# A change to a kernel

A Trainium2 kernel in Tile for eight cores. Each change is traced through the code before it is run; then its result is given, and at the end why.

## The inputs

From the reference program:

~~~python
D_MODEL = 1024
BATCH = 1
SEQ = 128
DEPTH = 2
DEC_BATCH = 1
DEC_SEQ = 1024
PAST_LEN = 128
GRID_W = 64
HEAD_DIM = 64
N_ATT_HEADS = 4
ATT_WIDTH = N_ATT_HEADS * 2 * HEAD_DIM
N_FOURIER_GROUPS = 4
FOURIER_GROUP_DIM = 64
FOURIER_WIDTH = N_FOURIER_GROUPS * FOURIER_GROUP_DIM
N_GMLP_HEADS = 4
GMLP_HEAD_DIM = 64
GMLP_WIDTH = N_GMLP_HEADS * GMLP_HEAD_DIM
CHUNK = 128
MIX_WIDTH = ATT_WIDTH + FOURIER_WIDTH + GMLP_WIDTH
IN_WIDTH = 4 * ATT_WIDTH + 2 * FOURIER_WIDTH + 3 * GMLP_WIDTH
ROPE_THETA = 10000.0
DEEPNORM_ALPHA = (2.0 * DEPTH) ** 0.25
DEEPNORM_BETA = (8.0 * DEPTH) ** -0.25
LN_EPS = 1e-5
RMS_EPS = 1e-5
BLOCK_Q = 128
kernel_name = 'hybrid_diffattn_fnet_gmlp_flow_step'
_drawn_inputs = setup_float32
def setup_float32(seed: int = 0) -> dict:
    key = jax.random.key(0)
    ks = jax.random.split(key, 20)
    f32 = jnp.float32
    def nrm(k, shape, s):
        return jax.random.normal(k, shape, f32) * s
    return {
        'x_prompt': nrm(ks[0], (BATCH, SEQ, D_MODEL), 1.0),
        'x_sample': nrm(ks[1], (DEC_BATCH, DEC_SEQ, D_MODEL), 1.0),
        'c': nrm(ks[2], (DEC_BATCH, D_MODEL), 1.0),
        'cache_k': nrm(ks[3], (DEC_BATCH, DEPTH, N_ATT_HEADS, PAST_LEN, 2 * HEAD_DIM), 1.0),
        'cache_v': nrm(ks[4], (DEC_BATCH, DEPTH, N_ATT_HEADS, PAST_LEN, 2 * HEAD_DIM), 1.0),
        'c_ctx': nrm(ks[5], (D_MODEL,), 1.0),
        'w_ada': nrm(ks[6], (DEPTH, D_MODEL, 3 * D_MODEL), D_MODEL ** -0.5),
        'b_ada': nrm(ks[7], (DEPTH, 3 * D_MODEL), 0.02),
        'w_in': nrm(ks[8], (DEPTH, D_MODEL, IN_WIDTH), D_MODEL ** -0.5),
        'w_out': nrm(ks[9], (DEPTH, MIX_WIDTH, D_MODEL), DEEPNORM_BETA * MIX_WIDTH ** -0.5),
        'lam_q1': nrm(ks[10], (DEPTH, HEAD_DIM), 0.1),
        'lam_k1': nrm(ks[11], (DEPTH, HEAD_DIM), 0.1),
        'lam_q2': nrm(ks[12], (DEPTH, HEAD_DIM), 0.1),
        'lam_k2': nrm(ks[13], (DEPTH, HEAD_DIM), 0.1),
        'subln_w': 1.0 + nrm(ks[14], (DEPTH, 2 * HEAD_DIM), 0.02),
        'fourier_w': nrm(ks[15], (DEPTH, N_FOURIER_GROUPS, FOURIER_GROUP_DIM, FOURIER_GROUP_DIM), FOURIER_GROUP_DIM ** -0.5),
        'gmlp_ws': nrm(ks[16], (DEPTH, N_GMLP_HEADS, CHUNK, CHUNK), CHUNK ** -0.5),
        'gmlp_bs': nrm(ks[17], (DEPTH, N_GMLP_HEADS, CHUNK), 0.02),
        'ln_g': 1.0 + nrm(ks[18], (DEPTH, D_MODEL), 0.02),
        'ln_b': nrm(ks[19], (DEPTH, D_MODEL), 0.02),
    }
def setup_float32(seed=0):
    import zlib
    import numpy as np
    out = dict(_drawn_inputs(seed))
    spreads = {}
    factors = {'cache_k': 6.319,
     'cache_v': 5.984,
     'lam_q1': 8.0,
     'lam_k1': 8.0,
     'lam_q2': 5.034,
     'lam_k2': 4.164,
     'subln_w': 8.0,
     'gmlp_bs': 8.0}
    for name, (base, spread) in spreads.items():
        noise = np.random.default_rng([zlib.crc32(name.encode()), seed]).standard_normal(out[name].shape)
        drawn = base * np.exp(spread * noise) if base else spread * noise
        out[name] = __import__('jax').numpy.asarray(drawn.astype(out[name].dtype))
    for name, factor in factors.items():
        out[name] = (out[name] * factor).astype(out[name].dtype)
    return out
def setup_inputs():
    return {k: jnp.asarray(v).astype(jnp.bfloat16) for k, v in setup_float32(0).items()}
~~~

## The kernel

This version passes the check below. Parts that the changes do not touch are left out, as marked.

~~~python
import math
import numpy as np
import ml_dtypes
import concourse.bass as bass
from concourse import mybir
BF = mybir.dt.bfloat16
F32 = mybir.dt.float32
I32 = mybir.dt.int32
ALU = mybir.AluOpType
ACTF = mybir.ActivationFunctionType
AX = mybir.AxisListType
G8 = [list(range(8))]
SH = ("core_a", "core_b", "hbm")
R = 144
ALPHA = 4.0 ** 0.25
EPS = 1e-5
def input_shard_spec():
    return {
        "x_prompt": (None, SH, None),
        "x_sample": (None, SH, None),
        "w_ada": (None, None, SH),
        "b_ada": (None, SH),
    }
def _consts():
    bf = ml_dtypes.bfloat16
    common = np.zeros((128, 512), np.float64)
    common[:, 0:128] = np.eye(128)
    k = np.arange(128)
    common[k, 128 + (k ^ 16)] = 1.0
    c = np.arange(64)
    ang = 2 * np.pi * ((c[:, None] * c[None, :]) % 64) / 64
    for g in range(2):
        common[g * 64:(g + 1) * 64, 256 + g * 64:256 + (g + 1) * 64] = np.cos(ang) / 8
        common[g * 64:(g + 1) * 64, 384 + g * 64:384 + (g + 1) * 64] = np.sin(ang) / 8
    per = np.zeros((8, 128, 288 + 2048), np.float64)
    inv = 10000.0 ** (-np.arange(16) / 16)
    p = np.arange(128)
    for r in range(8):
        n = r * 128 + np.arange(128)
        d = p % 64
        pos = np.where((d < 32)[:, None], (n // 64)[None, :], (n % 64)[None, :]).astype(np.float64)
        a = pos * inv[d % 16][:, None]
        sign = np.where((d % 32) < 16, -1.0, 1.0)[:, None]
        per[r, :, 0:128] = np.cos(a)
        per[r, :, 128:256] = np.sin(a) * sign
        nc_ = r * 16 + np.arange(16)
        ac = 2 * np.pi * ((p[:, None] * nc_[None, :]) % 128) / 128
        per[r, :, 256:272] = np.cos(ac) / math.sqrt(128)
        per[r, :, 272:288] = -np.sin(ac) / math.sqrt(128)
        for j in range(8):
            l = j * 128 + p
            al = 2 * np.pi * ((l[:, None] * n[None, :]) % 1024) / 1024
            per[r, :, 288 + j * 256:288 + j * 256 + 128] = np.cos(al) / 32
            per[r, :, 288 + j * 256 + 128:288 + (j + 1) * 256] = -np.sin(al) / 32
    return common.astype(bf), per.astype(bf)
def op(bank=None, after=(), since=None, cols=None, **alts):
    if "P" in alts and cols is None:
        cols = alts["P"] * 2400.0
    return bank, after, since, alts, cols
class Streams:
    LAT = 0.17
    TICK = 3.4133
    GROUPS = {"S0": ("S00", "S01", "S02"), "S1": ("S10", "S11", "S12")}
    def __init__(self, make):
        self.make = make
        self.reset()
    def reset(self, phase=0.0, prio={}):
        self.t = dict.fromkeys("PAVG", 0.0)
        self.ev = {}
        self.streams = []
        self.cur = 0.0
        self.owner = {}
        self.prio = prio
        self.phase = phase
        self.cols = {-1: 3100.0, -2: 3100.0}
        self.bank = dict.fromkeys(("z0", "z1") + self.GROUPS["S0"] + self.GROUPS["S1"], 0.0)
    def speed(self, t):
        k = int((t + self.phase) // self.TICK)
        if self.cols.get(k - 1, 0.0) < 3100.0:
            return 0.5
        return 0.8125 if self.cols.get(k - 2, 0.0) >= 3100.0 else 1.0
    def count(self, b, d, n):
        k = int((b + self.phase) // self.TICK)
        while n > 0:
            f = min(1.0, ((k + 1) * self.TICK - self.phase - b) / d) if d > 0 else 1.0
            self.cols[k] = self.cols.get(k, 0.0) + n * f
            n -= n * f
            d -= (k + 1) * self.TICK - self.phase - b
            b = (k + 1) * self.TICK - self.phase
            k += 1
            if d <= 1e-9:
                break
    def spawn(self, gen, name):
        r = next(gen, None)
        if r is not None:
            self.streams.append([gen, self.prio.get(name, 0.0), self.cur, r, name])
    def done(self, name):
        self.ev[name] = self.cur
    def free(self, tile):
        for k in self.owner.pop(id(tile))[0]:
            self.bank[k] = self.cur
    def start(self, ready, after, since):
        ts = [self.ev.get(a) if not isinstance(a, float) else a for a in after]
        return None if None in ts else max([ready if since is None else since] + ts)
    def find(self, kind, t0):
        if kind == "S":
            c = [(max(self.bank[k] for k in ks), ks) for ks in self.GROUPS.values() if all(self.bank[k] is not None for k in ks)]
            return min(c, default=None)
        c = [(max(self.bank[k], t0), (k,)) for k in ("z0", "z1") if self.bank[k] is not None]
        want = [self.start(r[2], r[3][1], r[3][2]) for r in self.streams if r[3][0] == "S"]
        if all(w is None or w > t0 + 2.5 for w in want):
            c += [(max(t, t0), (k,)) for k, t in self.bank.items() if k[0] == "S" and t is not None]
        return min(c, default=None)
    def run(self):
        while self.streams:
            best = None
            for i, (g, prio, ready, (kind, after, since, alts, cols), name) in enumerate(self.streams):
# ... lines 118 to 126 left out
                for e, d in alts.items():
                    b = max(t0, self.t[e])
                    key = (b + prio + (d if len(alts) > 1 else 0.0), prio, i)
                    if best is None or key < best[0]:
                        best = (key, i, e, b, d, ks)
# ... lines 132 to 140 left out
            self.cur = end
            st[2] = end if since is None else max(st[2], end)
            r = e
            if ks:
                r = self.make(ks[0][:2] if len(ks) == 3 else ks[0])
                for k in ks:
                    self.bank[k] = None
# ... lines 148 to 152 left out
def kernel(tc, ins, outs):
    nc = tc.nc
    V, S, T, P, Y = nc.vector, nc.scalar, nc.tensor, nc.gpsimd, nc.sync
# ... lines 156 to 158 left out
    with tc.sbuf_pool(name="w", bufs=1) as W, tc.sbuf_pool(name="a", bufs=1) as A, \
            tc.sbuf_pool(name="t", bufs=1) as B, tc.psum_pool(name="ps", bufs=2) as PS:
        pz = [PS.tile([128, 512], F32, tag="z%d" % i, name="z%d" % i, bufs=1) for i in range(2)]
        pS = [PS.tile([128, 1536], F32, tag="S%d" % i, name="S%d" % i, bufs=1) for i in range(2)]
        turn = [0, 0]
        def bank(tag):
            k = int(tag[1])
            if tag[0] == "z":
                return pz[k][:]
            return pS[k][:] if len(tag) == 2 else pS[k][:, 512 * int(tag[2]):512 * int(tag[2]) + 512]
        def shaped(a, shape, dt=F32):
            n = math.prod(shape[1:])
            a = (a if dt == F32 else a.bitcast(dt))[0:shape[0], 0:n]
            if len(shape) == 3:
                return a.rearrange("p (a b) -> p a b", a=shape[1])
            if len(shape) == 4:
                return a.rearrange("p (a b c) -> p a b c", a=shape[1], b=shape[2])
            return a
        def zt(shape=None, dt=F32):
            turn[0] ^= 1
            return shaped(bank("z%d" % turn[0]), shape or [128, 512], dt)
        def st():
            turn[1] ^= 1
            return bank("S%d" % turn[1])
        Q = Streams(bank)
        ET = mybir.EngineType
        with tc.manual_schedule(engines={ET.PE, ET.Activation, ET.DVE, ET.SP}):
            DEPTH = 3
            chain = []
            def dep(a, b, why):
                tc.add_manual_dep(a.ins, b.ins.name, mybir.DependencyInfo(mybir.DependencyClass.Sync, mybir.DependencyReason.DATA), reason=why)
            def ld(out, in_, after=None):
                i = Y.dma_start(out=out, in_=in_)
                if len(chain) >= DEPTH:
                    dep(i, chain[-DEPTH], "bounded load queue")
                if after is not None:
                    dep(i, after, "load order")
                chain.append(i)
            vr = A.tile([22, 128], BF, name="vr")
# ... lines 198 to 201 left out
            com = W.tile([128, 512], BF, name="com")
            Y.dma_start(out=com[:], in_=d_common[:, :])
            wada = [W.tile([128, 8, 384], BF, name=f"wada{l}", tag="wada") for l in range(2)]
            def load_wada(l, raw=False):
                (Y.dma_start if raw else ld)(out=wada[l][:], in_=ins["w_ada"][l].rearrange("(k p) c -> p k c", p=128))
            xr = B.tile([128, 1024], BF, name="xr", tag="xr", bufs=2)
            xc0 = A.tile([16, 1024], BF, name="xc0")
            Y.dma_start(out=xc0[:], in_=ins["x_prompt"][0])
            Y.dma_start(out=xr[:], in_=ins["x_sample"][0])
            load_wada(0, True)
            win = [{}, {}]
            def load_win(l, name, c0, n, after=None):
                if name in "kvqg" and len(name) == 1:
                    pair = "kv" if name in "kv" else "qg"
                    if pair not in win[l]:
                        win[l][pair] = W.tile([128, 8, 1024], BF, name=f"w{pair}{l}", tag=f"w{pair}")
                    o = 512 * pair.index(name)
                    t = win[l][pair][:, :, o:o + 512]
                else:
                    t = W.tile([128, 8, n], BF, name=f"w{name}{l}", tag=f"w{name}")[:]
# ... lines 222 to 225 left out
            def load_wout(l):
                t = W.tile([128, 8, 1024], BF, name=f"wout{l}", tag="wout")
                src = ins["w_out"][l].rearrange("(k p) c -> p k c", p=128)
                for k in (4, 6, 0, 2):
                    ld(t[:, k:k + 2, :], src[:, k:k + 2, :])
                win[l]["out"] = t
            load_win(0, "k", 512, 512)
            pid = Y.partition_id()
            per = W.tile([128, 288 + 2048], BF, name="per")
            per_src = d_per[bass.ds(pid, 1), :, :].rearrange("a p c -> (a p) c")
            ident = com[:, 0:128]
            perm = com[:, 128:256]
            cosT = per[:, 0:128]
            sinT = per[:, 128:256]
            onesk = W.tile([128, 128], BF, name="onesk")
            V.memset(onesk[:], 1.0 / 1024)
            ones1 = W.tile([128, 128], BF, name="ones1")
            V.memset(ones1[:], 1.0)
            epsT = W.tile([128, 1], F32, name="epsT")
            V.memset(epsT[:], EPS)
            def warm(n):
                z = zt()
                for _ in range(n):
                    T.matmul(z[:], onesk[:], wz[:], start=True, stop=True)
            wz = W.tile([128, 512], BF, name="wz")
            V.memset(wz[:], 0.0)
            warm(8)
            def rsqrt(out, v, eps):
                S.activation(out, v, ACTF.Ln, bias=eps)
                S.activation(out, out, ACTF.Exp, scale=-0.5)
            def rstd_rows(src, name):
                p = src.shape[0]
                bs = B.tile([p, 2, 6], F32, tag=name + "_b", name=name + "b")
                for i in range(2):
                    V.bn_stats(bs[:, i, :], src[:, 512 * i:512 * i + 512])
                mv = B.tile([p, 2], F32, tag=name + "_m", name=name + "m")
                V.bn_aggr(mv[:], bs[:].rearrange("p a b -> p (a b)"))
                rs = B.tile([p, 1], F32, tag=name + "_r", name=name + "_r")
                rsqrt(rs[:], mv[:, 1:2], epsT[0:p, 0:1])
                return mv[:, 0:1], rs[:, 0:1]
            def norm_rows(src, st=None):
                m, rs = st or rstd_rows(src, "ln" + str(src.shape[0]))
                n = B.tile([src.shape[0], 1024], BF, tag="nrm" + str(src.shape[0]), name="nrm")
                V.tensor_scalar(n[:], src, m, rs, ALU.subtract, ALU.mult)
                return n
            def bl(t, n):
                return t.unsqueeze(2).to_broadcast([t.shape[0], t.shape[1], n])
            def bm(t, n):
                return t.unsqueeze(1).to_broadcast([t.shape[0], n, t.shape[1]])
            def norm_cols(src, out):
                sq = B.tile([128, 8, 16], BF, tag="csq", name="csq")
                hi = B.tile([128, 8, 16], BF, tag="chi", name="chi")
# ... lines 278 to 285 left out
                m = B.tile([128, 2, 16], F32, tag="cm", name="cm")
                S.copy(m[:], ps[:])
                yield
                v_ = B.tile([128, 16], F32, tag="cv_", name="cv_")
                P.tensor_tensor(v_[:], m[:, 0, :], m[:, 0, :], ALU.mult)
                P.tensor_tensor(v_[:], m[:, 1, :], v_[:], ALU.subtract)
                rs = B.tile([128, 16], F32, tag="crs", name="crs")
                rsqrt(rs[:], v_[:], epsT[:, 0:1])
                yield
                t = B.tile([128, 8, 16], F32, tag="ct", name="ct")
# ... lines 296 to 301 left out
            cT = A.tile([128, 22], F32, name="cT")
            V.tensor_copy(cT[:], cT_ps[:])
            ce = A.tile([128, 16], F32, name="ce")
            S.activation(ce[:], cT[:, 0:16], ACTF.Exp, scale=-1.0)
            st128 = rstd_rows(xr[:], "ln128")
            V.tensor_scalar(ce[:], ce[:], 1e30, 1.0, ALU.min, ALU.add)
            V.reciprocal(ce[:], ce[:])
            sc = A.tile([128, 2, 8], BF, name="sc")
            V.tensor_mul(sc[:].rearrange("p a b -> p (a b)"), cT[:, 0:16], ce[:])
            def mod_mine(l):
                mp = zt([128, 3, 2])
                for t in range(3):
                    for k in range(8):
                        T.matmul(mp[:, t, :], wada[l][:, k, t * 128:(t + 1) * 128], sc[:, :, k], start=(k == 0), stop=(k == 7))
                mm = A.tile([128, 3, 2], F32, name=f"mm{l}")
                return mm, V.tensor_add(mm[:], mp[:], cT[:, 16 + 3 * l:19 + 3 * l].unsqueeze(2).to_broadcast([128, 3, 2]))
            def gather(dst, src, stream, pattern="R p f -> S p R f"):
                with tc.collective(replica_groups=G8, shared_outs=[dst], sems=1, stream=stream) as cc:
                    (recv,) = cc.sems
                    cc.remote_dma_broadcast_einops(dst, src, remote_sem=recv, repeat=pattern)
                    cc.wait_inc(recv, 16, acquire=[dst])
            modg = [A.tile([128, 8, 6], F32, name=f"modg{l}") for l in range(2)]
            n16 = norm_rows(xc0[:], st16)
            nrm = norm_rows(xr[:], st128)
            m0, m0i = mod_mine(0)
            gather(modg[0][:], m0[:].rearrange("p a b -> p (a b)"), "m")
            xcp = zt([128, 8, 16], BF)
            for k in range(8):
                T.transpose(xcp[:, k, :], xc0[:, k * 128:(k + 1) * 128], ident[0:16, 0:16])
            xc = B.tile([128, 8, 16], F32, tag="xc", name="xc", bufs=2)
            S.copy(xc[:], xcp[:])
            xcn_ = zt([128, 8, 16], BF)
            for k in range(8):
                T.transpose(xcn_[:, k, :], n16[:, k * 128:(k + 1) * 128], ident[0:16, 0:16])
            nc0 = B.tile([128, 8, 16], F32, tag="ct", name="ct")
            V.tensor_copy(nc0[:], xcn_[:])
            warm(6)
            ld(per[:, 0:288], per_src[:, 0:288], m0i)
            load_win(0, "v", 1024, 512, after=m0i)
            load_win(0, "q", 0, 512)
            v2 = A.tile([34, 128], BF, name="v2")
            P.dma_start(out=v2[0:16, :], in_=ins["ln_g"][:, :].rearrange("l (a b) -> (l a) b", b=128))
            P.dma_start(out=v2[16:32, :], in_=ins["ln_b"][:, :].rearrange("l (a b) -> (l a) b", b=128))
            P.dma_start(out=v2[32:34, :], in_=ins["subln_w"][:, :])
            lamt = A.tile([2, 4, 64], BF, name="lamt")
            for i, n in enumerate(["lam_q1", "lam_k1", "lam_q2", "lam_k2"]):
                P.dma_start(out=lamt[:, i, :], in_=ins[n][:, :])
            ck = A.tile([128, 2, 4, 128], BF, name="ck")
            cv = W.tile([128, 2, 4, 128], BF, name="cv")
            gw = A.tile([128, 2, 4, 128], BF, name="gw")
            wf = A.tile([128, 2, 2, 128], BF, name="wf")
            V.memset(wf[:], 0.0)
            bsT = W.tile([128, 2, 2, R], BF, name="bsT")
            bsf = A.tile([128, 2, 2, 128], BF, name="bsf")
            def load_cache(l):
                ld(out=ck[:, l], in_=ins["cache_k"][0, l].rearrange("h k d -> k h d"))
                ld(out=cv[:, l], in_=ins["cache_v"][0, l].rearrange("h k d -> k h d"))
            load_cache(0)
            def load_small(l):
                ld(out=gw[:, l], in_=ins["gmlp_ws"][l].rearrange("h p q -> p h q"))
                for half in range(2):
                    ld(
                        out=wf[half * 64:half * 64 + 64, l, :, half * 64:half * 64 + 64],
                        in_=ins["fourier_w"][l].rearrange("(p h) m e -> h m p e", h=2)[half])
                    ld(
                        out=bsf[half * 64:half * 64 + 64, l, :, :],
                        in_=ins["gmlp_bs"][l].rearrange("(p h) q -> h p q", h=2)[half].unsqueeze(0).to_broadcast([64, 2, 128]))
            def load_lnp(l):
                g_ = W.tile([128, 1024], BF, name=f"gR{l}", tag="gR")
                b_ = W.tile([128, 1024], BF, name=f"bR{l}", tag="bR")
                ld(out=g_[:], in_=ins["ln_g"][l:l + 1, :].to_broadcast([128, 1024]))
                ld(out=b_[:], in_=ins["ln_b"][l:l + 1, :].to_broadcast([128, 1024]))
                return g_, b_
            RL = (("f", 2048), ("m", 2816), ("gf", 2304), ("u", 2560), ("gm", 3072))
            def params_phases():
                v2p = zt([128, 34], BF)
                T.transpose(v2p[:], v2[:], ident[0:34, 0:34])
                V.tensor_copy(v2T[:], v2p[:])
                ones2 = A.tile([2, 128], F32, name="ones2")
                V.memset(ones2[:], 1.0)
                lp = A.tile([2, 2, 64], F32, name="lp")
                V.tensor_mul(lp[:], lamt[:, 0::2, :], lamt[:, 1::2, :])
                ls = A.tile([2, 2], F32, name="ls")
                V.reduce_sum(ls[:], lp[:], axis=AX.X)
                S.activation(ls[:], ls[:], ACTF.Exp)
                yield
                nl = A.tile([2, 1], F32, name="nl")
                V.tensor_sub(nl[:], ls[:, 1:2], ls[:, 0:1])
                i2 = A.tile([2, 2], F32, name="i2")
                V.tensor_scalar_mul(i2[:], ident[0:2, 0:2], nl[:, 0:1])
                yield
                nlp = zt([128, 2])
                T.matmul(nlp[:], ones2[:], i2[:], start=True, stop=True)
                for l in range(2):
                    V.tensor_scalar_add(nlam[:, l:l + 1], nlp[:, l:l + 1], -lam_init[l])
                    V.tensor_scalar_mul(idL[:, l, :], ident, nlam[:, l:l + 1])
                    V.tensor_scalar_mul(subs[:, l:l + 1], v2T[:, 32 + l:33 + l], (1.0 - lam_init[l]) * math.sqrt(128.0))
            v2T = A.tile([128, 34], F32, name="v2T")
            nlam = W.tile([128, 2], F32, name="nlam")
            subs = W.tile([128, 2], F32, name="subs")
            lam_init = [0.8 - 0.6 * math.exp(-0.3 * l) for l in range(2)]
            ckT = W.tile([128, 2, 4, 128], BF, name="ckT")
            wsT = W.tile([128, 2, 4, 128], BF, name="wsT")
            wsTo = W.tile([128, 2, 4, 16], BF, name="wsTo")
            cw = W.tile([128, 2, 2, 2, 128], BF, name="cw")
            pidp = S.partition_id()
            TIMES = [dict(kall=0., vall=1.5, fall=9.5, per=11., small=15.3, wout=21.5, wada1=26., ck1=32., wgf=0., wu=0., wgm=4.5, wg=8.2),
                     dict(kall=0., vall=3., fall=6.5, per=0., small=0., wout=0., wgf=0., wu=0., wgm=0., wg=0.)]
            PRIO = [dict(context=-2.41, context_kv=-2.04, flip0=-2.57, flip1=-2.36, flip2=-2.39, flip3=-2.17, fourier=-2.39, gate0=-2.39, gate2=-1.75, gate4=-2.36, gate6=-2.06, gateNone=-2.58, gate_row=-2.39, gmlp=-2.39, keep_warm=0.25, params_b=-2.39, prep_keys=-1.56, prep_next=0.0, scores0=-2.75, scores1=-2.39, scores2=-2.39, scores3=-2.1, split_rows=-2.39, tail=-2.31, values0=-2.34, values1=-2.39, values2=-2.39, values3=-2.39),
                    dict(context=-0.48, context_kv=-0.41, flip0=-1.15, flip1=-0.48, flip2=-1.18, flip3=-0.39, fourier=-0.48, gate0=-0.23, gate2=-0.48, gate4=-0.48, gate6=-0.48, gateNone=0.0, gate_row=-0.34, gmlp=-0.48, keep_warm=0.6, params_b=-0.81, scores0=-0.62, scores1=-0.48, scores2=-0.48, scores3=-0.48, split_rows=-0.49, tail=-0.47, values0=-0.48, values1=-0.6, values2=-0.48, values3=-0.63)]
            def trans4(src, dst, copy=None):
                pp = zt([128, 4, 128], BF)
                for h in range(4):
                    T.transpose(pp[:, h, :], src[:, h, :], ident)
                (copy or V.tensor_copy)(dst, pp[:])
            qcp = W.tile([128, 4, 32], BF, name="qcp")
            V.memset(qcp[:], 0.0)
            idL = W.tile([128, 2, 128], BF, name="idL")
            qp = W.tile([128, 2, 4, 128], BF, name="qp")
            V.memset(qp[:], 0.0)
            for l in range(2):
                w = win[l]
                lat = l == 1
                mg = modg[l][:].rearrange("p r (j m) -> p (r j) m", m=2)
                s1 = B.tile([128, 8, 2], F32, tag="s1", name="s1")
                V.tensor_scalar_add(s1[:], mg[:, 8:16, :], 1.0)
                hT = B.tile([128, 8, R], BF, tag="hT", name="hT")
                V.tensor_mul(nc0[:], nc0[:], bl(s1[:, :, 1], 16))
                V.tensor_add(hT[:, :, 128:R], nc0[:], bl(mg[:, 0:8, 1], 16))
                npb = [zt([128, 4, 128], BF) for _ in range(2)]
                for k in range(8):
                    T.transpose(npb[k % 2][:, k // 2, :], nrm[:, k * 128:(k + 1) * 128], ident)
                for k in range(8):
                    src = npb[k % 2][:, k // 2, :]
                    if k % 2 == 0:
                        V.tensor_scalar(hT[:, k, 0:128], src, s1[:, k, 0:1], mg[:, k, 0:1], ALU.mult, ALU.add)
                    else:
                        S.activation(hT[:, k, 0:128], src, ACTF.Identity, bias=mg[:, k, 0:1], scale=s1[:, k, 0:1])
                def proj(ps_ap, wt, col):
                    for k in range(8):
                        T.matmul(ps_ap, wt[:, k, col:col + 128], hT[:, k, :], start=(k == 0), stop=(k == 7))
                def rowproj(ps_ap, wt, c0, n):
                    for k in range(8):
                        T.matmul(ps_ap, hT[:, k, 0:128], wt[:, k, c0:c0 + n], start=(k == 0), stop=(k == 7))
                def ctxproj(ps_ap, wt, col):
                    for k in range(8):
                        T.matmul(ps_ap, wt[:, k, col:col + 128], hT[:, k, 128:R], start=(k == 0), stop=(k == 7))
                def two(s, i):
                    return s[:, 512 * i:512 * i + 288].rearrange("p (a b) -> p a b", a=2)
                pk = B.tile([128, 576], BF, tag="pk", name="pk")
                pp = params_phases() if l == 0 else iter(())
                s = st()
                for h in range(4):
                    proj(two(s, h // 2)[:, h % 2, :], w["k"], h * 128)
                ksb = B.tile([128, 4, R], BF, tag="ksb", name="ksb")
                t1 = B.tile([128, 4, 128], BF, tag="rk1", name="rk1")
                t2 = B.tile([128, 4, 128], BF, tag="rk2", name="rk2")
                for i in range(2):
                    S.copy(ksb[:, 2 * i:2 * i + 2, :], two(s, i))
                sw = [zt([128, 2, 128]) for _ in range(2)]
                for i in range(2):
                    sl = slice(2 * i, 2 * i + 2)
                    T.matmul(sw[i][:], perm, ksb[:, sl, 0:128], start=True, stop=True)
                    V.tensor_mul(t1[:, sl], ksb[:, sl, 0:128], bm(cosT, 2))
                    V.tensor_mul(t2[:, sl], sw[i][:], bm(sinT, 2))
                    V.tensor_add(pk[:, 256 * i:256 * i + 256].rearrange("p (a b) -> p a b", a=2), t1[:, sl], t2[:, sl])
                S.copy(pk[:, 512:576].rearrange("p (a b) -> p a b", a=4), ksb[:, :, 128:R])
                kall = W.tile([128, 8, 576], BF, name="kall", tag="kall")
                gather(kall[:], pk[:], "k")
                if l == 0:
                    pass
                next(pp, None)
                pv = B.tile([128, 576], BF, tag="pv", name="pv")
                s = st()
                rowproj(s[:, 0:512], w["v"], 0, 512)
                for t in range(4):
                    ctxproj(s[:, 512 + 16 * t:528 + 16 * t], w["v"], t * 128)
                S.copy(pv[:, 0:512], s[:, 0:512])
                V.tensor_copy(pv[:, 512:576], s[:, 512:576])
                vall = W.tile([128, 8, 576], BF, name="vall", tag="vall")
                gather(vall[:], pv[:], "v")
                next(pp, None)
                s = st()
                for h in range(4):
                    proj(two(s, h // 2)[:, h % 2, :], w["q"], h * 128)
                qsb = B.tile([128, 4, R], BF, tag="qsb", name="qsb")
                q1 = B.tile([128, 4, 128], F32, tag="rq1", name="rq1")
                q2 = B.tile([128, 4, 128], F32, tag="rq2", name="rq2")
                for i in range(2):
                    S.activation(qsb[:, 2 * i:2 * i + 2, :], two(s, i), ACTF.Copy, scale=0.125)
                sw = [zt([128, 2, 128]) for _ in range(2)]
                for i in range(2):
                    sl = slice(2 * i, 2 * i + 2)
# ... lines 495 to 520 left out
                pf = B.tile([128, 320], BF, tag="pf", name="pf")
                vm = B.tile([128, 8, 64], BF, tag="vm", name="vm")
# ... lines 523 to 525 left out
                for t in range(4):
                    wt = w["f"] if t < 2 else w["m"]
                    ctxproj(s[:, 1024 + 16 * t:1040 + 16 * t], wt, (t % 2) * 128)
                S.copy(pf[:, 0:256], s[:, 0:256])
                V.tensor_copy(pf[:, 256:320], s[:, 1024:1088])
                S.copy(vm[:, 0:4, :].rearrange("p a b -> p (a b)"), s[:, 512:768])
                fall = W.tile([128, 8, 320], BF, name="fall", tag="fall")
                gather(fall[:], pf[:], "f")
                sg = B.tile([128, 8, R], BF, tag="sg", name="sg")
                uT = B.tile([128, 2, R], BF, tag="uT", name="uT")
                mT = B.tile([128, 8, R], BF, tag="mT", name="mT")
                gB = B.tile([128, 1024], BF, tag="gB", name="gB")
                CP = {"A": S.copy, "V": V.tensor_copy, "G": P.tensor_copy}
                EG = {"V": V, "G": P}
                Q.reset((.5, 0.)[l], PRIO[l])
                def gates(*jobs):
                    for name, wt, c0, a, tag in jobs:
# ... lines 543 to 553 left out
                        zs = B.tile([128, 2, R], F32, tag={"a": "zsa", "b": "zsb", "c": "ksb", "d": "pk"}[tag], name="zs")
# ... lines 555 to 557 left out
                        e = B.tile([128, 2, R], F32, tag={"a": "tha", "b": "thb", "c": "qsb", "d": "pv"}[tag], name="th")
# ... lines 559 to 567 left out
                def scores(h, m):
# ... lines 569 to 573 left out
                    ng = B.tile([128, 1], F32, tag="ls_g", name="ng", bufs=8)
                    V.tensor_reduce(ng[:], s[:, 0:1152], axis=AX.X, op=ALU.max, negate=True)
                    yield op(A=1.2, after=[("aT", 0, j0) for j0 in (0, 5) if h == 3])
                    pe = B.tile([128, 1152], BF, tag="ls_p%d%d" % (h % 3, m), name="pe")
                    sm = B.tile([128, 1], F32, tag="ls_m", name="sm", bufs=8)
# ... lines 579 to 582 left out
                def flip(h, aT, j0, n):
                    tp = yield op("z", P=.055 * n)
                    tb = tp.bitcast(BF)
                    for j in range(n):
                        T.transpose(tb[:, 128 * j:128 * j + 128], probs[h, 1][0][:, (j0 + j) * 128:(j0 + j + 1) * 128], ident)
                    e = yield op(A=.055 + .106 * n, V=.065 + .067 * n)
                    CP[e](aT[:, j0:j0 + n, :], tb[:, 0:128 * n].rearrange("p (a b) -> p a b", a=n))
                    Q.free(tp)
                    Q.done(("aT", h, j0))
                def weights(s0, s1_, tag, bufs):
                    yield op(V=.08)
                    r1 = B.tile([128, 1], F32, tag=tag + "_r", name="r1", bufs=bufs)
                    V.reciprocal(r1[:], s1_[:])
                    yield op(V=.22)
                    d = B.tile([128, 128], BF, tag=tag + "_d", name="d1", bufs=bufs)
                    V.tensor_scalar(d[:], idL[:, l, :], s0[:, 0:1], r1[:, 0:1], ALU.mult, ALU.mult)
                    return d
                def rms(o_ps, s0, tag, bufs):
                    e_ = B.tile([128, 1], F32, tag=tag + "_e", name="e_", bufs=bufs)
                    P.tensor_scalar(e_[:], s0[:], s0[:, 0:1], 128.0 * EPS, ALU.mult, ALU.mult)
                    yield op(A=.26)
                    junk = B.tile([128, 128], BF, tag=tag + "_j", name="junk", bufs=2)
                    ss = B.tile([128, 1], F32, tag=tag + "_s", name="ss", bufs=bufs)
                    S.activation(junk[:], o_ps, ACTF.Square, accum_out=ss[:])
                    yield op(A=.19)
                    S.activation(ss[:], ss[:], ACTF.Ln, bias=e_[:, 0:1])
                    yield op(A=.10)
                    S.activation(ss[:], ss[:], ACTF.Exp, scale=-0.5)
                    return ss
                def values(h):
# ... lines 613 to 624 left out
                    aT = B.tile([128, 9, 128], BF, tag="aT%d" % (h % 2), name="aT")
# ... lines 626 to 629 left out
                    for j in range(9):
                        rhs = vall[:, j, 128 * h:128 * h + 128] if j < 8 else cv[:, l, h, :]
                        T.matmul(o, aT[:, j, :], rhs, start=(j == 0), stop=(j == 8))
                    Q.done(("av", h))
                    rs = yield from rms(o, s0, "lr", 4)
                    yield op(V=.2)
                    osb = B.tile([128, 128], BF, tag="osb", name="osb", bufs=4)
# ... lines 637 to 645 left out
                kcf = B.tile([128, 4, 8, 16], BF, tag="kcf", name="kcf")
                zcf = B.tile([128, 4, 8, 16], BF, tag="zcf", name="zcf")
                vc = B.tile([128, 512], BF, tag="vc", name="vc")
                kc = B.tile([128, 4, 128], BF, tag="kc", name="kc")
                def tr4(src, dst):
                    z_ = yield op("z", P=.3)
                    z = shaped(z_, [128, 4, 128], BF)
                    for t in range(4):
                        T.transpose(z[:, t, :], src[:, t].rearrange("p r i -> p (r i)") if len(src.shape) == 4 else src[:, t], ident)
                    e = yield op(A=.48, V=.35)
                    CP[e](dst, z)
                    Q.free(z_)
                def norm_cols(src, out):
                    t0 = Q.cur
                    yield op(A=.16)
                    hi = B.tile([128, 8, 16], BF, tag="chi", name="chi")
                    S.copy(hi[:], src)
                    yield op(since=t0, G=.38)
                    sq = B.tile([128, 8, 16], BF, tag="csq", name="csq")
# ... lines 665 to 671 left out
                    m = B.tile([128, 2, 16], F32, tag="cm", name="cm")
# ... lines 673 to 675 left out
                    v_ = B.tile([128, 16], F32, tag="cv_", name="cv_")
# ... lines 677 to 681 left out
                    rs = B.tile([128, 16], F32, tag="crs", name="crs")
# ... lines 683 to 686 left out
                    t = B.tile([128, 8, 16], F32, tag="ct", name="ct")
# ... lines 688 to 692 left out
                def context(xc, last):
# ... lines 694 to 698 left out
                    xa = B.tile([128, 8, 16], F32, tag="xa", name="xa")
                    P.tensor_scalar(xa[:], xc[:], ALPHA, 0.0, ALU.mult, ALU.add)
                    pr = []
                    for m in range(2):
# ... lines 703 to 709 left out
                        ng = B.tile([128, 1], F32, tag="cs_g", name="ng", bufs=2)
                        V.tensor_reduce(ng[:], z[:, 0:128], axis=AX.X, op=ALU.max, negate=True)
                        yield op(A=.35)
                        pe = B.tile([128, 128], BF, tag="cs_p", name="pe", bufs=2)
                        sm = B.tile([128, 1], F32, tag="cs_m", name="sm", bufs=2)
# ... lines 715 to 717 left out
                    (p0, s0), (p1, s1_) = pr
                    d = yield from weights(s0, s1_, "cw", 1)
                    b3 = yield op("z", P=.12, after=["vc"])
                    T.matmul(b3[:, 0:128], p0[:], ident, start=True, stop=False)
                    T.matmul(b3[:, 0:128], p1[:], d[:], start=False, stop=True)
                    e = yield op(A=.16, V=.2)
                    aTc = B.tile([128, 128], BF, tag="aTc", name="aTc")
                    CP[e](aTc[:], b3[:, 0:128])
                    yield op(P=.25)
                    for h in range(4):
                        T.matmul(b3[32 * h:32 * h + 32, 128:256], aTc[:, 32 * h:32 * h + 32], vc[:, 128 * h:128 * h + 128],
                                 start=True, stop=True, tile_position=(0, 32 * h))
                    rs = yield from rms(b3[:, 128:256], s0, "cr", 1)
                    yield op(V=.2)
                    oc = B.tile([128, 128], BF, tag="oc", name="oc")
# ... lines 733 to 747 left out
                    rc = B.tile([128, 8, 16], F32, tag="rc", name="rc")
# ... lines 749 to 752 left out
                    got = []
                    yield from norm_cols(rc[:], got)
                    yield op(G=.38)
                    xn = B.tile([128, 8, 16], F32, tag="xc", name="xc", bufs=2)
# ... lines 757 to 760 left out
                    if not last:
                        yield from norm_cols(xn[:], xcn)
                        return
                    yield op(A=.16)
                    xb = B.tile([128, 8, 16], BF, tag="xb", name="xb")
# ... lines 766 to 771 left out
                    xp_sb = B.tile([16, 1024], BF, tag="nrm16", name="xp_sb")
                    S.copy(xp_sb[:], xo2)
                    Q.free(z)
                    xp_all = W.tile([16, 8, 1024], BF, name="xp_all", tag="wqg")
                    gather(xp_all[:], xp_sb[:], "p")
                    Y.dma_start(out=outs[0][0].rearrange("(r p) f -> p r f", p=16), in_=xp_all[:])
                def context_kv():
                    yield op(V=.0, after=["zcf"])
                    yield from tr4(zcf, vc[:].rearrange("p (a b) -> p a b", a=4))
                    Q.done("vc")
                    yield from tr4(kcf, kc[:])
                    Y.dma_start(out=outs[3][0, l].rearrange("h k d -> k h d"), in_=vc[:].rearrange("p (h d) -> p h d", h=4))
                    Y.dma_start(out=outs[2][0, l].rearrange("h k d -> k h d"), in_=kc[:])
                fc = B.tile([128, 256], BF, tag="fc", name="fc")
                def split_rows():
                    yield op(G=.55, after=["fall"])
                    zf_ = B.tile([128, 4, 8, 16], BF, tag="zfc", name="zfc")
# ... lines 789 to 800 left out
                def fourier():
# ... lines 802 to 807 left out
                    zf = B.tile([128, 2, 2, R], BF, tag="zf", name="zf")
# ... lines 809 to 824 left out
                def gmlp():
                    yield op(A=.5, after=["vm"])
                    vsq = B.tile([128, 8, 64], F32, tag="rq2", name="vsq")
                    S.activation(vsq[:], vm[:], ACTF.Square)
                    vs = B.tile([128, 8], F32, tag="vs", name="vs")
                    vq = B.tile([128, 8], F32, tag="vq", name="vq")
# ... lines 831 to 838 left out
                    vt = B.tile([128, 8], F32, tag="vt", name="vt")
# ... lines 840 to 846 left out
                    vn = B.tile([128, 8, 64], BF, tag="vn", name="vn")
                    vd = B.tile([128, 8, 64], F32, tag="rq2", name="vd")
# ... lines 849 to 859 left out
                    gt_ = B.tile([128, 2, R], BF, tag="gt_", name="gt_")
# ... lines 861 to 867 left out
                def gate_row():
                    gd = B.tile([128, 8, 128], BF, tag="rq1", name="gd")
                    yield op(G=2.8)
                    for k in range(8):
                        P.tensor_scalar(gd[:, k, :], ident, mg[:, 16 + k, 0:1], 1.0, ALU.mult, ALU.mult)
                    for i in range(2):
                        gp = yield op("z", P=.22)
                        T.matmul(gp[:], ones1[:], gd[:, 4 * i:4 * i + 4, :], start=True, stop=True)
                        e = yield op(A=.48, V=.6)
                        CP[e](gB[:, 512 * i:512 * i + 512], gp[:])
                        Q.free(gp)
                    Q.done("gB")
                def params_b():
                    yield op(V=.0, after=["small"])
                    yield from tr4(gw[:, l], wsT[:, l])
                    yield op(A=.12)
                    S.copy(wsTo[:, l], wsT[:, l, :, bass.ds(pidp * 16, 16)])
# ... lines 885 to 899 left out
                def tail():
# ... lines 901 to 908 left out
                    rr = B.tile([128, 1024], F32, tag="rr", name="rr")
                    bs = B.tile([128, 2, 6], F32, tag="lnr_b", name="lnrb")
# ... lines 911 to 923 left out
                    for i in range(2):
                        yield op(since=ts[i], V=.6)
                        V.scalar_tensor_tensor(rr[:, sl[i]], xr[:, sl[i]], ALPHA, rr[:, sl[i]], ALU.mult, ALU.add)
                        ts[i] = Q.cur
                    for i in range(2):
                        yield op(since=ts[i], V=.6)
                        V.bn_stats(bs[:, i, :], rr[:, sl[i]])
                    yield op(V=.1)
                    mv = B.tile([128, 2], F32, tag="lnr_m", name="lnrm")
                    V.bn_aggr(mv[:], bs[:].rearrange("p a b -> p (a b)"))
                    t0 = Q.cur
                    yield op(A=.19)
                    rs = B.tile([128, 1], F32, tag="lnr_r", name="lnr_r")
                    S.activation(rs[:], mv[:, 1:2], ACTF.Ln, bias=epsT[:, 0:1])
                    yield op(A=.1)
                    S.activation(rs[:], rs[:], ACTF.Exp, scale=-0.5)
                    t1_ = Q.cur
                    for i in range(2):
                        yield op(since=t0, V=.6)
                        V.scalar_tensor_tensor(rr[:, sl[i]], rr[:, sl[i]], mv[:, 0:1], gR[:, sl[i]], ALU.subtract, ALU.mult)
                        ts[i] = Q.cur
                    xn = B.tile([128, 1024], BF, tag="xr", name="xr", bufs=2)
                    for i in range(2):
                        yield op(since=max(ts[i], t1_), V=.6)
                        V.scalar_tensor_tensor(xn[:, sl[i]], rr[:, sl[i]], rs[:, 0:1], bR[:, sl[i]], ALU.mult, ALU.add)
                        ts[i] = Q.cur
                    xrn.append(xn)
                    if l == 0:
                        bs = B.tile([128, 2, 6], F32, tag="ln128_b", name="ln128b")
                        for i in range(2):
                            yield op(since=ts[i], V=.6)
                            V.bn_stats(bs[:, i, :], xn[:, sl[i]])
                        yield op(V=.1)
                        mv = B.tile([128, 2], F32, tag="ln128_m", name="ln128m")
                        V.bn_aggr(mv[:], bs[:].rearrange("p a b -> p (a b)"))
                        yield op(A=.19)
                        rs = B.tile([128, 1], F32, tag="ln128_r", name="ln128_r")
                        S.activation(rs[:], mv[:, 1:2], ACTF.Ln, bias=epsT[:, 0:1])
                        yield op(A=.1)
                        S.activation(rs[:], rs[:], ACTF.Exp, scale=-0.5)
                        n = B.tile([128, 1024], BF, tag="nrm128", name="nrm")
                        t0 = Q.cur
                        for i in range(2):
                            yield op(since=t0, V=.25)
                            V.tensor_scalar(n[:, sl[i]], xn[:, sl[i]], mv[:, 0:1], rs[:, 0:1], ALU.subtract, ALU.mult)
                        xrn.append(n)
                        Q.done("end")
                def keep_warm():
                    while "end" not in Q.ev:
                        z = yield op("z", P=.22)
                        if "end" not in Q.ev:
                            T.matmul(z, onesk[:], wz[:], start=True, stop=True)
                        Q.free(z)
                def prep_next():
                    z_ = yield op("z", P=.3, cols=50.0, after=["wada1"])
                    mp = shaped(z_, [128, 3, 2])
                    for t in range(3):
                        for k in range(8):
                            T.matmul(mp[:, t, :], wada[1][:, k, t * 128:(t + 1) * 128], sc[:, :, k], start=(k == 0), stop=(k == 7))
                    yield op(V=.1)
                    m1 = A.tile([128, 3, 2], F32, name="mm1")
                    V.tensor_add(m1[:], mp, cT[:, 19:22].unsqueeze(2).to_broadcast([128, 3, 2]))
                    Q.free(z_)
                    gather(modg[1][:], m1[:].rearrange("p a b -> p (a b)"), "m")
                def prep_keys():
                    yield op(V=.0, after=["ck1"])
                    yield from tr4(ck[:, 1], ckT[:, 1])
                xrn = []
                for name, t in TIMES[l].items():
                    Q.ev[name] = t
                for h in range(4):
                    for m in range(2):
                        Q.spawn(scores(h, m), "scores%d" % h)
                for h in range(4):
                    Q.spawn(values(h), "values%d" % h)
                for job in (("wgf", w["gf"], 0, 4, "a"), ("wu", w["u"], 0, None, "a"), ("wg", w["g"], 0, 0, "c"),
                            ("wgm", w["gm"], 0, 6, "b"), ("wg", w["g"], 256, 2, "d")):
                    Q.spawn(gates(job), "gate%s" % job[3])
                for g_ in (context(xc, l == 1), context_kv(), split_rows(), fourier(), gmlp(), gate_row(), params_b(), tail(), keep_warm()) + ((prep_next(), prep_keys()) if l == 0 else ()):
                    Q.spawn(g_, g_.__name__)
                Q.run()
                xc = xcn[0]
                xr = xrn[0]
                if l == 0:
                    nc0, nrm = xcn[1], xrn[1]
                    gR, bR = load_lnp(1)
                    load_wout(1)
            xs_all = W.tile([128, 8, 1024], BF, name="xs_all", tag="wkv")
            gather(xs_all[:], xr[:], "x")
            Y.dma_start(out=outs[1][0].rearrange("(r p) f -> p r f", p=128), in_=xs_all[:])
~~~

## The check

Each version is built for the chip and then run in the instruction-level simulator with its race detector on. The run must end, and the outputs must be finite and agree with the reference within bounds. A version can fail by a data race, a semaphore race, a deadlock, NaN or inf, wrong values, a read of memory that it has not written, or a refusal by the build. The simulator fills memory that was never written with NaN and refuses most reads of bytes that still belong to an earlier tile. Tile gives a tile its slot at its first write; tiles of one tag take their slots in the order in which the code first writes them, while other ready work may be reordered; a deadlock over slots is found when the kernel is built.

## Change 1, to the kernel above

~~~diff
--- before.py
+++ after.py
@@ -3,6 +3,7 @@
 import ml_dtypes
 import concourse.bass as bass
 from concourse import mybir
+from concourse.replica_groups import get_cc_xor_peer_info
 BF = mybir.dt.bfloat16
 F32 = mybir.dt.float32
 I32 = mybir.dt.int32
@@ -407,8 +408,8 @@
             pidp = S.partition_id()
             TIMES = [dict(kall=0., vall=1.5, fall=9.5, per=11., small=15.3, wout=21.5, wada1=26., ck1=32., wgf=0., wu=0., wgm=4.5, wg=8.2),
                      dict(kall=0., vall=3., fall=6.5, per=0., small=0., wout=0., wgf=0., wu=0., wgm=0., wg=0.)]
-            PRIO = [dict(context=-2.41, context_kv=-2.04, flip0=-2.57, flip1=-2.36, flip2=-2.39, flip3=-2.17, fourier=-2.39, gate0=-2.39, gate2=-1.75, gate4=-2.36, gate6=-2.06, gateNone=-2.58, gate_row=-2.39, gmlp=-2.39, keep_warm=0.25, params_b=-2.39, prep_keys=-1.56, prep_next=0.0, scores0=-2.75, scores1=-2.39, scores2=-2.39, scores3=-2.1, split_rows=-2.39, tail=-2.31, values0=-2.34, values1=-2.39, values2=-2.39, values3=-2.39),
-                    dict(context=-0.48, context_kv=-0.41, flip0=-1.15, flip1=-0.48, flip2=-1.18, flip3=-0.39, fourier=-0.48, gate0=-0.23, gate2=-0.48, gate4=-0.48, gate6=-0.48, gateNone=0.0, gate_row=-0.34, gmlp=-0.48, keep_warm=0.6, params_b=-0.81, scores0=-0.62, scores1=-0.48, scores2=-0.48, scores3=-0.48, split_rows=-0.49, tail=-0.47, values0=-0.48, values1=-0.6, values2=-0.48, values3=-0.63)]
+            PRIO = [dict(context=-0.89, context_kv=-0.89, flip0=-1.36, flip1=-0.86, flip2=-0.89, flip3=-1.13, fourier=-0.93, gate0=-0.89, gate2=-0.78, gate4=-0.89, gate6=-0.89, gateNone=-0.89, gate_row=-0.89, gmlp=-0.92, keep_warm=0.05, params_b=-1.27, prep_keys=-0.02, prep_next=0.0, scores0=-0.89, scores1=-0.89, scores2=-0.89, scores3=-0.89, split_rows=-0.89, tail=-0.89, values0=-0.89, values1=-0.89, values2=-0.89, values3=-0.89),
+                    dict(context=-0.37, context_kv=-0.3, flip0=-1.03, flip1=-0.51, flip2=-0.63, flip3=-0.38, fourier=-0.19, gate0=-0.37, gate2=-1.77, gate4=-0.37, gate6=-0.37, gateNone=-0.37, gate_row=0.0, gmlp=-0.49, keep_warm=0.6, params_b=-0.82, scores0=-1.34, scores1=-0.37, scores2=-0.37, scores3=-0.37, split_rows=-0.37, tail=-0.03, values0=-0.37, values1=-0.37, values2=-0.29, values3=-0.37)]
             def trans4(src, dst, copy=None):
                 pp = zt([128, 4, 128], BF)
                 for h in range(4):
@@ -1009,5 +1010,20 @@
                     gR, bR = load_lnp(1)
                     load_wout(1)
             xs_all = W.tile([128, 8, 1024], BF, name="xs_all", tag="wkv")
-            gather(xs_all[:], xr[:], "x")
-            Y.dma_start(out=outs[1][0].rearrange("(r p) f -> p r f", p=128), in_=xs_all[:])
+            V.tensor_copy(xs_all[:, 0, :], xr[:])
+            with tc.collective(replica_groups=G8, shared_outs=[xs_all[:]], sems=1, stream="x") as cc:
+                (recv,) = cc.sems
+                peers = {}
+                for arm in tc.SwitchCoreId([ET.Pool], n=128):
+                    r = arm.logical % 8
+                    if r:
+                        to = get_cc_xor_peer_info(arm.logical, r, node_id_4=arm.node_id_4)
+                        cc.remote_dma(xs_all[:, r, :], xr[:], remote_sem=recv, pid=to.peer_pid,
+                                      routing_id=to.peer_routing_id, dma_engine_mask=to.peer_dma_mask)
+                    else:
+                        cc.wait_entry_barrier(synchronizes=[xs_all[:]])
+                        n_in = sum(get_cc_xor_peer_info(arm.logical ^ x, x, node_id_4=arm.node_id_4).peer_dma_mask.bit_count()
+                                   for x in range(1, 8))
+                        cc.wait_inc(recv, n_in, acquire=[xs_all[:]])
+            with tc.If(pid == 0):
+                Y.dma_start(out=outs[1][0].rearrange("(r p) f -> p r f", p=128), in_=xs_all[:])
~~~

### Trace

**Step 1. The diff, hunk by hunk.**
- Imports: adds `get_cc_xor_peer_info`, a host-side helper. No device bytes.
- `PRIO`: both dicts of stream priorities get new numbers. The keys stay the same; no buffer, tag or shape is named. They alter the order in which `Q.run()` emits steps.
- End of kernel: `gather(xs_all[:], xr[:], "x")` and the unconditional store to `outs[1]` go. In their place come a VectorE copy into `xs_all[:, 0, :]`, a collective on stream "x" with one semaphore `recv`, a per-core switch on Pool, and a store under `tc.If(pid == 0)`. `xs_all` keeps its shape [128, 8, 1024], BF16 and tag "wkv".

**Step 2. The priorities.** Can a new number produce an emission order that breaks data flow? `key = (b + prio + ..., prio, i)` only picks among candidates. `start` returns None while any name in `after` is missing from `ev`, and a generator advances only past its own yield. Layer 0 names: context through values3, with `prep_keys` and `prep_next`, all present; layer 1 lacks those two, as before, and `self.prio.get(name, 0.0)` covers absence. Lines 118 to 126 and 132 to 140 of `run` are left out, so the skip of non-ready streams is not visible; `start` shows its intent.

**Step 3. Tags under a new order.** Could a reordered stream write a newer tile of a tag before the older one's last reader is emitted?
- `ls_p%d%d` uses `h % 3`, so h=3 reuses the h=0 tile. The printed `after=[("aT", 0, j0) for j0 in (0, 5) if h == 3]` holds the h=3 write until both flips of h=0 are emitted, whatever the priorities.
- `ls_g` and `ls_m` have 8 buffers for 8 (h, m) pairs.
- `cs_p` has 2 for m = 0, 1.
- `rq2`: vsq, then vd, are within one generator.
- `aT%d` alternates by h: h=2 reuses h=0. Its guard lies among lines 613 to 629, left out; `Q.done(("av", h))` is the event such a guard would use.
- The gates' tags "ksb", "pk", "qsb", "pv" reuse tiles whose printed readers (copies and gathers) are emitted before `Q.reset`. Two jobs are given the letter "a", that of zsa and tha; their bodies are partly left out.

Nothing printed depends on a priority value for correctness.

**Step 4. PSUM banks under the new order.** `run` sets `self.bank[k] = None` when a bank is handed out, and `find` accepts only banks that are not None; `free` restores them at the current time. Two live users cannot get the same bank. Actual engine ordering comes from the tile dependencies on `pz` and `pS`.

**Step 5. What each core executes in the switch.** Is the loop over 128 arms a sequence of 128 sends? `SwitchCoreId([ET.Pool], n=128)` makes one arm per core, so a core runs its own arm only. Within a group of eight:
- Core 1: r=1, peer is 1 ^ 1 = 0, slot 1.
- Core 4: r=4, peer 0, slot 4.
- Core 7: r=7, peer 0, slot 7.
- Core 0: takes `else` and receives.

With logical 9, r=1 and 9 ^ 1 = 8, again the first of its eight. This is therefore a gather to core 0, not an exchange. Slot r on core 0 holds core r's rows, and `"(r p) f -> p r f"` puts them at rows 128r to 128r+127. The order is right.

**Step 6. Slot 0.** Who writes it? `V.tensor_copy(xs_all[:, 0, :], xr[:])`: [128, 1024] BF16 on both sides, SBUF to SBUF, legal on VectorE. By then `xr = xrn[0]` is the layer-1 `xn`. Both halves are written by VectorE earlier; the Trainium skill warns that same-engine read-after-write still needs a semaphore, and Tile generates those from the tile's access history. Seven remote slots plus this one fill all eight.

**Step 7. Semaphore count.** `n_in` sums `peer_dma_mask.bit_count()` over x = 1..7, each asked for source `arm.logical ^ x` with xor x. On core 0 that is `get_cc_xor_peer_info(x, x)`, the same call that sender x makes with `arm.logical = x, r = x`. Each participating DMA engine posts one +1 after its own data, as the Trainium skill describes, so masks and target agree. A total counts every engine of all seven senders, so it cannot be met early by one fast sender. The old 16 belonged to the einops broadcast and goes with it.

**Step 8. Readiness of core 0's buffer.** "wkv" held layer-1 `k` and `v` weights. Can a fast sender overwrite them while core 0's matmuls still read? The collective names `shared_outs=[xs_all[:]]`; core 0 calls `wait_entry_barrier(synchronizes=[xs_all[:]])`, tying that barrier to its own accesses. Senders do not call it explicitly. Neither did `gather`, whose remote write followed the collective's opening directly, so the send call carries its own entry wait; core 0 has no send and so names it. That reading is consistent but not printed. Besides, the local copy is a tracked first write of the slot after those weight readers.

**Step 9. Waits lost with the old gather.** Cores 1 to 7 no longer wait for arrivals. They receive none, and their slots 1 to 7 are never read there because the store is skipped. Core 0's store is ordered by `wait_inc(recv, n_in, acquire=[xs_all[:]])`. `xr` is not rewritten after the send.

**Step 10. The conditional store.** `pid = Y.partition_id()` is a value on SP, and the only instruction inside is an SP DMA, so condition and user match. Pool is absent from the manual engine set, but remote sends went through it in the earlier collectives too; the switch names only Pool.

**Step 11. Outputs on other cores.** `outs[1]` is now stored by core 0 only, where earlier every core stored a full identical copy. If the check reads each core's copy, seven are unwritten and read as NaN. The printed code states no output placement. The gather-to-core-0 design depends on core 0's copy being the one taken; the whole hunk is coherent around that.

**Step 12. Weighing.** No certain fault was found. The riskiest new access is the seven remote writes into core 0's `xs_all`, closed on arrival by `cc.wait_inc(recv, n_in, acquire=[xs_all[:]])`. Remaining doubts are the unwritten copies on cores 1 to 7 (NaN) and, less, the sender-side entry wait (a race). The forecast is a pass.

Verdict before the run: it passes the check (chance of passing: 68 in 100).

### Result

The version passed the check.

## Why change 1 passed

A near version read memory that it had not written, or went out of bounds:

~~~text
concourse.bass_interp.WorkerFailure: Worker process crashed during simulation: 2 (exit code 1), 3 (exit code 1), 4 (exit code 1), 5 (exit code 1), 6 (exit code 1), 7 (exit code 1), 8 (exit code 1)
Worker 2 raised RuntimeError: Attempt to read data for sbuf tensor xs_all_2145 (id: 316) accessed memory that's potentially conflicting with
- wkv1_493 (line 218, id: 78)
(The other workers' errors are in this exception's `raised`, and on stderr.)
~~~

From that version to this one:

~~~diff
--- before.py
+++ after.py
@@ -1026,3 +1026,4 @@
                                    for x in range(1, 8))
                         cc.wait_inc(recv, n_in, acquire=[xs_all[:]])
-            Y.dma_start(out=outs[1][0].rearrange("(r p) f -> p r f", p=128), in_=xs_all[:])
+            with tc.If(pid == 0):
+                Y.dma_start(out=outs[1][0].rearrange("(r p) f -> p r f", p=128), in_=xs_all[:])
~~~

The place most likely to break is the final store. In the arms, core r sends `xr` to slot r of its peer, and r ^ r = 0, so within the group only core 0 receives. On cores 1 to 7 the kernel writes just slot 0 of `xs_all`, by `V.tensor_copy(xs_all[:, 0, :], xr[:])`. Slots 1 to 7 there are never written in this tile, and its tag "wkv" is shared with the weight tile the message calls `wkv1`.

The near version ran the full-tile `Y.dma_start` on every core. Its message lists workers 2 to 8, seven in all (likely cores 1 to 7), with worker 1 absent, and worker 2 was refused a read of `xs_all` still conflicting with `wkv1`. `with tc.If(pid == 0):` is the only difference, and it leaves the store to the one core whose eight slots are filled.

On core 0, `acquire=[xs_all[:]]` makes the store wait for `n_in`, summed from the same peer masks that the senders pass. The old `gather` filled every slot on every core, so no guard was needed.

The deciding rule, from the message and the stated check, is that most reads, this store's among them, may not touch bytes still belonging to an earlier tile.

On a chip. No chip run of this version is shown, and a pass in the simulator leaves that open.

The trace in hindsight. The forecast was right. Step 9 decided it, with "their slots 1 to 7 are never read there because the store is skipped"; the near version's run shows what happens without that skip. Step 12 ranked the remote writes above the store guard, although the only fault a run shows is the unguarded store.

Step 11's doubt about unwritten copies on cores 1 to 7 is settled: the check passes with core 0 alone storing `outs[1]`. Step 8's send-side entry wait and step 10's Pool claim were guesses from unprinted code, and no race was reported. Steps 2 and 3 leaned partly on left-out lines of `run`, `values` and `gates`.

To carry over. When an all-gather becomes a gather to one core, list per core which slots of the destination are still written, and check that every later read of the whole tile is restricted to the core that has them all.
